# A change to a kernel

A Trainium2 kernel in Tile for eight cores. Each change is traced through the code before it is run; then its result is given, and at the end why.

## The reference

~~~python
import jax, jax.numpy as jnp
from jax import lax
import numpy as np
D_MODEL = 1024
BATCH = 1
SEQ = 512
DEPTH = 2
N_A_LAYERS = DEPTH // 2
N_B_LAYERS = DEPTH - N_A_LAYERS
FOX_HEADS = 16
FOX_HEAD_DIM = D_MODEL // FOX_HEADS
FOX_WIDTH = FOX_HEADS * FOX_HEAD_DIM
FOX_IN_COLS = 3 * FOX_WIDTH + FOX_HEADS
MLA_HEADS = 8
QK_NOPE_DIM = 128
QK_ROPE_DIM = 64
V_HEAD_DIM = 128
Q_LORA_RANK = 384
KV_LORA_RANK = 256
ROPE_BASE = 10000.0
D_FF = 4 * D_MODEL
Q_BLOCK = 128
EPS = 1e-6
kernel_name = "yoco_fox_mla_hybrid"
def rms_norm(x, g):
    xf = x.astype(jnp.float32)
    y = xf * lax.rsqrt(jnp.mean(xf * xf, axis=-1, keepdims=True) + EPS)
    return (y * g.astype(jnp.float32)).astype(x.dtype)
def sq_relu_mlp(h, w_up, w_down):
    return jnp.square(jax.nn.relu(h @ w_up)) @ w_down
def rope_tables(seq_len, dim):
    inv = 1.0 / (ROPE_BASE ** (jnp.arange(0, dim, 2, dtype=jnp.float32) / dim))
    ang = jnp.arange(seq_len, dtype=jnp.float32)[:, None] * inv[None, :]
    return jnp.cos(ang), jnp.sin(ang)
def apply_rope(t, cos, sin):
    cos = cos.astype(t.dtype)
    sin = sin.astype(t.dtype)
    half = t.shape[-1] // 2
    t1, t2 = t[..., :half], t[..., half:]
    return jnp.concatenate([t1 * cos - t2 * sin, t2 * cos + t1 * sin], axis=-1)
def causal_block_attention(logits_fn, q_parts, v):
    B, S = v.shape[0], v.shape[1]
    nb = S // Q_BLOCK
    blocks = tuple(jnp.moveaxis(t.reshape((B, nb, Q_BLOCK) + t.shape[2:]), 1, 0) for t in q_parts)
    kpos = jnp.arange(S)
    def one_block(args):
        i, qb = args
        logits = logits_fn(qb)
        qpos = i * Q_BLOCK + jnp.arange(Q_BLOCK)
        logits = jnp.where(kpos[None, :] <= qpos[:, None], logits, -jnp.inf)
        p = jax.nn.softmax(logits, axis=-1).astype(v.dtype)
        return jnp.einsum('bhqk,bkhd->bqhd', p, v)
    out = lax.map(one_block, (jnp.arange(nb), blocks))
    return jnp.moveaxis(out, 0, 1).reshape((B, S) + out.shape[3:])
def fox_mixer(h, w_in, b_f, w_out):
    B, S, _ = h.shape
    proj = h @ w_in
    q = proj[..., :FOX_WIDTH].reshape(B, S, FOX_HEADS, FOX_HEAD_DIM)
    k = proj[..., FOX_WIDTH:2 * FOX_WIDTH].reshape(B, S, FOX_HEADS, FOX_HEAD_DIM)
    v = proj[..., 2 * FOX_WIDTH:3 * FOX_WIDTH].reshape(B, S, FOX_HEADS, FOX_HEAD_DIM)
    f_logit = proj[..., 3 * FOX_WIDTH:].astype(jnp.float32) + b_f.astype(jnp.float32)
    cum = jnp.cumsum(jax.nn.log_sigmoid(f_logit), axis=1)
    c_keys = jnp.transpose(cum, (0, 2, 1))
    scale = FOX_HEAD_DIM ** -0.5
    def logits_fn(qb):
        q_blk, c_blk = qb
        s = jnp.einsum('bqhd,bkhd->bhqk', q_blk, k, preferred_element_type=jnp.float32) * scale
        return s + jnp.transpose(c_blk, (0, 2, 1))[..., None] - c_keys[:, :, None, :]
    ctx = causal_block_attention(logits_fn, (q, cum), v)
    return ctx.reshape(B, S, FOX_WIDTH) @ w_out
def mla_shared_kv(stream, kv_norm_g, w_kv_a, kv_a_norm_g, w_kv_b, cos, sin):
    B, S, _ = stream.shape
    src = rms_norm(stream, kv_norm_g)
    kv_a = src @ w_kv_a
    c_kv = rms_norm(kv_a[..., :KV_LORA_RANK], kv_a_norm_g)
    k_rope = apply_rope(kv_a[..., KV_LORA_RANK:], cos, sin)
    kv_b = (c_kv @ w_kv_b).reshape(B, S, MLA_HEADS, QK_NOPE_DIM + V_HEAD_DIM)
    k_nope = kv_b[..., :QK_NOPE_DIM]
    v = kv_b[..., QK_NOPE_DIM:]
    return k_nope, k_rope, v
def mla_mixer(h, w_q_a, q_a_norm_g, w_q_b, w_out, k_nope, k_rope, v, cos, sin):
    B, S, _ = h.shape
    c_q = rms_norm(h @ w_q_a, q_a_norm_g)
    q = (c_q @ w_q_b).reshape(B, S, MLA_HEADS, QK_NOPE_DIM + QK_ROPE_DIM)
    q_nope = q[..., :QK_NOPE_DIM]
    q_rope = apply_rope(q[..., QK_NOPE_DIM:], cos[:, None, :], sin[:, None, :])
    scale = (QK_NOPE_DIM + QK_ROPE_DIM) ** -0.5
    def logits_fn(qb):
        qn, qr = qb
        s = jnp.einsum('bqhd,bkhd->bhqk', qn, k_nope, preferred_element_type=jnp.float32)
        s = s + jnp.einsum('bqhr,bkr->bhqk', qr, k_rope, preferred_element_type=jnp.float32)
        return s * scale
    ctx = causal_block_attention(logits_fn, (q_nope, q_rope), v)
    return ctx.reshape(B, S, MLA_HEADS * V_HEAD_DIM) @ w_out
def setup_float32(seed: int = 0) -> dict:
    key = jax.random.key(0)
    ks = jax.random.split(key, 24)
    def w(k, shape, fan_in):
        return jax.random.normal(k, shape, jnp.float32) * (fan_in ** -0.5)
    def gain(k, shape):
        return 1.0 + 0.02 * jax.random.normal(k, shape, jnp.float32)
    return {
        "x": jax.random.normal(ks[0], (BATCH, SEQ, D_MODEL), jnp.float32),
        "norm_mix_g": gain(ks[1], (DEPTH, D_MODEL)),
        "norm_ffn_g": gain(ks[2], (DEPTH, D_MODEL)),
        "fox_w_in": w(ks[3], (N_A_LAYERS, D_MODEL, FOX_IN_COLS), D_MODEL),
        "fox_b_f": 1.0 + 0.1 * jax.random.normal(ks[4], (N_A_LAYERS, FOX_HEADS), jnp.float32),
        "fox_w_out": w(ks[5], (N_A_LAYERS, FOX_WIDTH, D_MODEL), FOX_WIDTH),
        "kv_norm_g": gain(ks[6], (D_MODEL,)),
        "mla_w_kv_a": w(ks[7], (D_MODEL, KV_LORA_RANK + QK_ROPE_DIM), D_MODEL),
        "mla_kv_a_norm_g": gain(ks[8], (KV_LORA_RANK,)),
        "mla_w_kv_b": w(ks[9], (KV_LORA_RANK, MLA_HEADS * (QK_NOPE_DIM + V_HEAD_DIM)), KV_LORA_RANK),
        "mla_w_q_a": w(ks[10], (N_B_LAYERS, D_MODEL, Q_LORA_RANK), D_MODEL),
        "mla_q_a_norm_g": gain(ks[11], (N_B_LAYERS, Q_LORA_RANK)),
        "mla_w_q_b": w(ks[12], (N_B_LAYERS, Q_LORA_RANK, MLA_HEADS * (QK_NOPE_DIM + QK_ROPE_DIM)), Q_LORA_RANK),
        "mla_w_out": w(ks[13], (N_B_LAYERS, MLA_HEADS * V_HEAD_DIM, D_MODEL), MLA_HEADS * V_HEAD_DIM),
        "ffn_w_up": w(ks[14], (DEPTH, D_MODEL, D_FF), D_MODEL),
        "ffn_w_down": w(ks[15], (DEPTH, D_FF, D_MODEL), D_FF),
        "final_norm_g": gain(ks[16], (D_MODEL,)),
    }
def reference_float32(x, norm_mix_g, norm_ffn_g, fox_w_in, fox_b_f, fox_w_out, kv_norm_g,
              mla_w_kv_a, mla_kv_a_norm_g, mla_w_kv_b, mla_w_q_a, mla_q_a_norm_g,
              mla_w_q_b, mla_w_out, ffn_w_up, ffn_w_down, final_norm_g):
    S = x.shape[1]
    cos, sin = rope_tables(S, QK_ROPE_DIM)
    k_nope = k_rope = v_shared = None
    for layer in range(DEPTH):
        h = rms_norm(x, norm_mix_g[layer])
        if layer < N_A_LAYERS:
            x = x + fox_mixer(h, fox_w_in[layer], fox_b_f[layer], fox_w_out[layer])
        else:
            b = layer - N_A_LAYERS
            x = x + mla_mixer(h, mla_w_q_a[b], mla_q_a_norm_g[b], mla_w_q_b[b], mla_w_out[b],
                              k_nope, k_rope, v_shared, cos, sin)
        x = x + sq_relu_mlp(rms_norm(x, norm_ffn_g[layer]), ffn_w_up[layer], ffn_w_down[layer])
        if layer == N_A_LAYERS - 1:
            k_nope, k_rope, v_shared = mla_shared_kv(x, kv_norm_g, mla_w_kv_a, mla_kv_a_norm_g,
                                                     mla_w_kv_b, cos, sin)
    return rms_norm(x, final_norm_g)
_drawn_inputs = setup_float32
def setup_float32(seed=0):
    import zlib
    import numpy as np
    out = dict(_drawn_inputs(seed))
    spreads = {}
    factors = {'norm_mix_g': 3.684,
     'kv_norm_g': 8.0,
     'mla_kv_a_norm_g': 8.0,
     'mla_q_a_norm_g': 8.0,
     'final_norm_g': 2.848}
    for name, (base, spread) in spreads.items():
        noise = np.random.default_rng([zlib.crc32(name.encode()), seed]).standard_normal(out[name].shape)
        drawn = base * np.exp(spread * noise) if base else spread * noise
        out[name] = __import__('jax').numpy.asarray(drawn.astype(out[name].dtype))
    for name, factor in factors.items():
        out[name] = (out[name] * factor).astype(out[name].dtype)
    return out
def setup_inputs():
    return {k: jnp.asarray(v).astype(jnp.bfloat16) for k, v in setup_float32(0).items()}
def reference(**inputs):
    out = reference_float32(**{k: v.astype(jnp.float32) for k, v in inputs.items()})
    return jax.tree.map(lambda v: v.astype(jnp.bfloat16), out)
~~~

## The kernel

This version passes the check below.

~~~python
import numpy as np
import concourse.bass as bass
from concourse import mybir
BF = mybir.dt.bfloat16
F32 = mybir.dt.float32
FP = mybir.dt.float16
A = mybir.ActivationFunctionType
OP = mybir.AluOpType
AX = mybir.AxisListType
G = [list(range(8))]
T = 512
SIZES = (256, 256)
OFF = tuple(sum(SIZES[:i]) for i in range(len(SIZES)))
NS = len(SIZES)
EPS = 1e-6
NEG = -1e30
C8 = ("core_a", "core_b", "hbm")
def input_shard_spec():
    return {
        "fox_b_f": (None, C8),
        "mla_w_kv_b": (None, C8),
        "mla_w_q_b": (None, None, C8),
        "ffn_w_up": (None, None, C8),
        "ffn_w_down": (None, C8, None),
    }
def _tables():
    inv = 1.0 / (10000.0 ** (np.arange(0, 64, 2, dtype=np.float32) / 64))
    ang = np.arange(T, dtype=np.float32)[:, None] * inv[None, :]
    c, s = np.cos(ang).T.astype(np.float32), np.sin(ang).T.astype(np.float32)
    tcs = np.concatenate([np.concatenate([c] * 4, 0), np.concatenate([s] * 4, 0)], 1)
    tk = np.concatenate([c, c, s, s], 0)
    i = np.arange(128)
    ident = np.eye(128)
    ms = np.where(i[None, :] > i[:, None], NEG, 0.0)
    sel = np.zeros((128, 256))
    sel[0:2, 0:128] = 1
    sel[2:4, 128:256] = 1
    cb = np.concatenate([ms, sel], 1)
    tri = (i[:, None] <= i[None, :]).astype(np.float32)
    return tcs, tk, cb, ident, tri
ENG = {"PE": mybir.EngineType.PE, "ACT": mybir.EngineType.Activation, "DVE": mybir.EngineType.DVE, "SP": mybir.EngineType.SP, "AQ": mybir.EngineType.Activation, "GQ": mybir.EngineType.Pool}
SEM = 130.0
RATE = 331.0
BEGIN = {"PE": 1270.0, "ACT": 1710.0, "DVE": 420.0, "SP": 370.0, "AQ": 370.0, "GQ": 1290.0}
HOLD = 11500.0
CHUNKS = (((4, 2, 2), (4, 2, 2)), ((4, 2, 2), (4, 2, 2)))
PARTS = ((0, 4), (4, 6), (6, 8))
DEPTH = (5000.0, 1500.0)
class View:
    def __init__(self, vt, idx, post=None):
        self.vt, self.idx, self.post = vt, idx, post
        sub = vt.ids[idx[1:]] if len(idx) > 1 else vt.ids
        p = idx[0]
        a, b, _ = p.indices(vt.shape[0])
        self.box = (a, b, int(sub.min()), int(sub.max()) + 1)
        self.n = sub.size
    def f(self, fn):
        return View(self.vt, self.idx, fn)
    def ap(self):
        r = self.vt.real[self.idx]
        return self.post(r) if self.post else r
class VT:
    def __init__(self, pg, shape, dt, tag, name):
        self.shape, self.dt, self.tag, self.name = shape, dt, tag, name
        self.ids = np.arange(int(np.prod(shape[1:]))).reshape(shape[1:])
        self.psum = tag == "ps"
        self.real, self.slot, self.left = None, None, 0
        self.acc = []
    def __getitem__(self, idx):
        return View(self, idx if isinstance(idx, tuple) else (idx,))
def touch(a, b):
    return a[0] < b[1] and b[0] < a[1] and a[2] < b[3] and b[2] < a[3]
class Clock:
    TICK, FULL, HOT, REST, NEED = 3413.3, 1 / 2.4, 1 / 1.95, 1 / 1.2, 3060.0
    def __init__(self):
        self.cols, self.streak = {}, {}
    def tick(self, t):
        return int((t + 1525.0) // self.TICK)
    def rate(self, k):
        if k not in self.streak:
            self.streak[k] = (self.streak.get(k - 1, 0) + 1) if self.cols.get(k - 1, 0.0) >= self.NEED else 0
        return (self.REST, self.FULL)[self.streak[k]] if self.streak[k] < 2 else self.HOT
    def run(self, t, cols, floor):
        left = cols
        while left > 0:
            k = self.tick(t)
            r = self.rate(k)
            end = (k + 1) * self.TICK - 1525.0
            n = min(left, max((end - t) / r, 1.0))
            self.cols[k] = self.cols.get(k, 0.0) + n
            left -= n
            t += n * r
        return t + floor
    def behind(self, t):
        k = self.tick(t)
        part = (t + 1525.0) / self.TICK - k
        return self.cols.get(k, 0.0) < self.NEED * min(1.3, 0.2 + 1.6 * part)
class Op:
    __slots__ = ("engs", "cost", "emit", "preds", "succs", "lat", "prio", "npred", "ready", "vts", "start", "end", "eng", "names", "gate", "bonus", "xfer", "wait", "idx", "stage", "cols", "extra")
class Program:
    def __init__(self, tc, sb, pp, counts):
        self.tc, self.sb, self.pp, self.counts = tc, sb, pp, counts
        self.ops = []
        self.n = 0
        self.stage = ""
        self.dests, self.cc, self.pushes = [], None, 0
        self.look, self.gap = LOOK
        self.bonus, self.after, self.tune, self.late, self.filler = {}, {}, {}, {}, None
    def tile(self, shape, dt, nm, tag=None):
        self.n += 1
        return VT(self, list(shape), dt, tag or nm + f"_{self.n}", f"{nm}_{self.n}")
    def op(self, engs, cost, emit, reads, writes, lat=SEM, xfer=0.0, cols=0.0, wait=700.0, extra=0.0):
        o = Op()
        o.engs = engs if isinstance(engs, tuple) else (engs,)
        o.cost = cost if isinstance(cost, dict) else {e: cost for e in o.engs}
        o.cols, o.wait, o.extra = cols, wait, extra
        o.emit, o.lat, o.xfer, o.stage = emit, lat, xfer, self.stage
        o.preds, o.succs, o.gate, o.names = {}, {}, None, []
        o.vts = list(dict.fromkeys(v.vt for v in reads + writes))
        o.idx = len(self.ops)
        for v in reads:
            for w, box, other in v.vt.acc:
                if w and touch(box, v.box):
                    o.preds[other] = 1
        for v in writes:
            for w, box, other in v.vt.acc:
                if touch(box, v.box):
                    o.preds[other] = 1
        o.preds.pop(o, None)
        for v in writes:
            b = v.box
            v.vt.acc = [(w, x, q) for w, x, q in v.vt.acc if not (b[0] <= x[0] and x[1] <= b[1] and b[2] <= x[2] and x[3] <= b[3])]
            v.vt.acc.append((True, b, o))
        for v in reads:
            v.vt.acc.append((False, v.box, o))
        for p in o.preds:
            p.succs[o] = 1
        self.ops.append(o)
        return o
    def schedule(self):
        level, prio = {}, {}
        for o in self.ops:
            for v in o.vts:
                v.slot, v.left = None, 0
        for o in reversed(self.ops):
            for v in o.vts:
                v.left += 1
            c = min(o.cost.values()) + o.lat + o.xfer
            level[o] = c + max((level[s] for s in o.succs), default=0.0)
            o.prio = max(level[o] + self.bonus.get(o.stage, 0.0) + self.tune.get(o.idx, 0.0), max((s.prio for s in o.succs), default=-1e9) + 1.0)
            o.npred, o.ready, o.start = len(o.preds), max(self.after.get(o.stage, 0.0), self.late.get(o.idx, 0.0)), None
        engs = sorted({e for o in self.ops for e in o.engs})
        free = {e: BEGIN[e] for e in engs}
        link = 0.0
        clock = Clock()
        slots = {k: [0.0] * n for k, n in self.counts.items()}
        waiting = [o for o in self.ops if o.npred == 0]
        order, t = [], 0.0
        todo = len(self.ops)
        dense = sum(o.engs[0] == "PE" for o in self.ops)
        while todo:
            done = later = False
            for e in engs:
                if free[e] > t:
                    continue
                best, alt = None, None
                if e == "SP" and link > t + DEPTH[t > HOLD]:
                    later = True
                    continue
                for o in waiting:
                    if e not in o.engs or o.ready > t:
                        continue
                    if best is not None and o.prio <= best.prio:
                        continue
                    if len(o.engs) > 1:
                        other = [x for x in o.engs if x != e][0]
                        if max(free[other], t) + o.cost[other] < t + o.cost[e]:
                            alt = o
                            continue
                    need = {}
                    for v in o.vts:
                        if v.tag in slots and v.slot is None:
                            need[v.tag] = need.get(v.tag, 0) + 1
                    if any(sum(1 for x in slots[k] if x <= t) < c for k, c in need.items()):
                        continue
                    best = o
                if best is None:
                    continue
                if e in ("PE", "ACT", "DVE"):
                    d = best.cost[e] if e != "PE" else best.cols * 0.5
                    nearer = [o for o in waiting if t < o.ready < t + self.look * d and e in o.engs and o.prio > best.prio + self.gap]
                    if nearer:
                        continue
                o = best
                done = True
                waiting.remove(o)
                for v in sorted(o.vts, key=lambda v: v.name):
                    if v.tag in slots and v.slot is None:
                        k = min((x, i) for i, x in enumerate(slots[v.tag]))[1]
                        v.slot = k
                        slots[v.tag][k] = float("inf")
                o.eng, o.start = e, t
                o.end = clock.run(t, o.cols, o.extra) if e == "PE" else t + o.cost[e]
                free[e] = o.end
                if o.xfer:
                    a = max(link, o.end + o.wait)
                    link = a + o.xfer
                    o.end = link
                    o.gate = a
                for v in o.vts:
                    v.left -= 1
                    if v.left == 0 and v.tag in slots:
                        slots[v.tag][v.slot] = o.end + SEM
                for s in o.succs:
                    s.npred -= 1
                    s.ready = max(s.ready, o.end + (o.lat if e != "PE" or "PE" not in s.engs else 0.0))
                    if s.npred == 0:
                        waiting.append(s)
                order.append(o)
                todo -= 1
                dense -= e == "PE"
            if not done:
                nxt = [free[e] for e in engs if free[e] > t] + [o.ready for o in waiting if o.ready > t]
                nxt += [x for s in slots.values() for x in s if t < x < float("inf")]
                if later:
                    nxt += [x for x in (link - DEPTH[0], link - DEPTH[1]) if x > t]
                nt = min(x for x in nxt if x > t)
                if dense and free["PE"] <= t and t > 600.0 and clock.behind(t):
                    f = Op()
                    f.engs, f.eng, f.vts, f.names, f.idx, f.stage, f.gate, f.xfer = ("PE",), "PE", (), None, -1, "fill", None, 0.0
                    f.start, f.end, f.emit, f.cost = t, clock.run(t, 128.0, 0.0), self.filler, {"PE": 60.0}
                    free["PE"] = f.end
                    order.append(f)
                    nt = min(nt, f.end)
                t = nt
        self.order = order
        self.length = max(o.end for o in order)
        return order
    def issue(self, hold):
        for v in self.dests:
            v.real = self.sb.tile(v.shape, v.dt, name=v.name)
        with self.tc.collective(replica_groups=G, shared_outs=[v.real[:] for v in self.dests], sems=self.pushes) as cc:
            self.cc = cc
            self._issue(hold)
    def _issue(self, hold):
        ends = sorted(((o.end, o.idx, o) for o in self.order if o.eng in ("PE", "ACT", "DVE") and o.names is not None))
        with self.tc.manual_schedule(engines=set(ENG.values())):
            for o in self.order:
                for v in sorted(o.vts, key=lambda v: v.name):
                    if v.real is None:
                        pool = self.pp if v.psum else self.sb
                        tag = f"{v.tag}{v.slot}" if v.slot is not None else v.tag
                        v.real = pool.tile(v.shape, v.dt, name=v.name, tag=tag, bufs=1)
                r = o.emit(o.eng)
                o.names = [i.ins.name for i in r]
                if o.eng == "SP" and o.start > hold:
                    early = [x for x in ends if x[0] < o.start and x[2].names]
                    if early:
                        self.tc.add_manual_dep(r[0].ins, early[-1][2].names[-1], mybir.DependencyInfo(mybir.DependencyClass.Sync, mybir.DependencyReason.SCHED_ONLY), reason="load after")
BONUS = {'x00': 950000.0, 'first': 900000.0, 'x0': 400000.0, 'w0': 350000.0, 'w1': 291450.0, 'w2': 209120.0, 'w3': 137760.0, 'x1': 131300.0, 'hT.0': 179450.0, 'qkv.0': 138400.0, 'fin': -100000.0, 'hT.1': 48270.0, 'qkv.1': -1160.0, 'fox.0': -74900.0, 'fox.1': -13580.0, 'out0.0': -17960.0, 'out0.1': -42830.0, 'up0.0': 6460.0, 'up0.1': 3660.0, 'down0.0': 13550.0, 'down0.1': -21170.0, 'mla.0': -44740.0, 'up1.0': 20440.0, 'up1.1': 7140.0, 'out1.0': -22790.0, 'out1.1': 16160.0, 'fold': -8930.0, 'down1.1': -23170.0, 'mla.1': -15270.0, 'attn.1': -29100.0, 'final.1': 10910.0, 'down1.0': -37070.0, 'attn.0': 15090.0, 'final.0': 1300.0}
LOOK = (0.6, 3000.0)
TUNE = {}
LATE = {}
AFTER = {"gc": 14500.0, "xres.0": 15000.0, "xres.1": 20000.0, "fin": 45000.0, "fold": 15000.0}
def kernel(tc, ins, outs):
    nc = tc.nc
    import ml_dtypes
    t_cs, t_k, t_cb, t_id, t_tri = _tables()
    d_cs = nc.inline_tensor(t_cs, "tab_cs")
    d_k = nc.inline_tensor(t_k, "tab_k")
    d_cb = nc.inline_tensor(t_cb.astype(ml_dtypes.bfloat16), "tab_cb")
    d_id = nc.inline_tensor(t_id.astype(ml_dtypes.bfloat16), "tab_id")
    d_tri = nc.inline_tensor(t_tri, "tab_tri")
    with tc.sbuf_pool(name="sb", bufs=1) as sb, tc.psum_pool(name="ps", bufs=1) as pp:
        _build(tc, nc, ins, outs, sb, pp, d_cs, d_k, d_cb, d_id, d_tri)
def _build(tc, nc, ins, outs, sb, pp, d_cs, d_k, d_cb, d_id, d_tri):
    counts = {"ps": 7, "ab": 2, "wa": 1, "xin": 8, "hT": 1, "dg": 2, "pt": 4, "pf": 4, "sqb": 4, "t1": 4, "wo": 1, "ta": 4, "sq": 3}
    alias = {"ya": "wo", "wout": "wo", "part": "xin", "wdn1": "hT", "t2": "t1", "wup1": "wa", "wq": "xin", "wk": "xin", "wv": "xin", "junk": "xin"}
    pg = Program(tc, sb, pp, counts)
    E = {"ACT": nc.scalar, "DVE": nc.vector}
    def t(shape, dt=BF, nm="t"):
        tag = alias.get(nm, nm)
        return pg.tile(shape, dt, nm, tag if tag in counts else None)
    def ps(shape=(128, 512), dt=F32):
        return pg.tile(shape, dt, "ps", "ps")
    def w16(v):
        return v.vt.dt != F32 and not v.vt.psum
    def pe(items, rate=1.0):
        cost, reads, writes, cols, extra, last = 0.0, [], [], 0.0, 0.0, 128
        for out, l, r, st, sp in items:
            c = max(59.0, r.n) * (4.0 if r.vt.dt == F32 else 1.0) * rate
            k = l.box[1] - l.box[0]
            extra += 100.0 if last != k else 0.0
            last = k
            c *= 0.5 if k == 64 else 1.0
            cols += c
            cost += c * 0.5
            reads += [l, r]
            writes.append(out)
        def emit(_):
            res = []
            for out, l, r, st, sp in items:
                if sp is None:
                    res.append(nc.tensor.transpose(out.ap(), l.ap(), r.ap()))
                else:
                    res.append(nc.tensor.matmul(out.ap(), l.ap(), r.ap(), start=st, stop=sp))
            return res
        return pg.op("PE", cost + extra, emit, reads, writes, cols=cols, extra=extra)
    def acc(out, pairs, first=True, last=True):
        n = len(pairs)
        return [(out, l, r, first and i == 0, last and i == n - 1) for i, (l, r) in enumerate(pairs)]
    def acost(src, n, ptr):
        return 53 + 0.83 * n + 93 * ptr + (0 if src.vt.psum else 93)
    def act(out, in_, func, scale=1.0, bias=0.0, accum=None):
        reads = [in_] + [x for x in (scale, bias) if isinstance(x, View)]
        ptr = len(reads) - 1 + (accum is not None)
        def emit(_):
            kw = {}
            if accum is not None:
                kw["accum_out"] = accum.ap()
            if not (isinstance(bias, float) and bias == 0.0):
                kw["bias"] = bias.ap() if isinstance(bias, View) else bias
            if not (isinstance(scale, float) and scale == 1.0):
                kw["scale"] = scale.ap() if isinstance(scale, View) else scale
            return [nc.scalar.activation(out.ap(), in_.ap(), func, **kw)]
        return pg.op("ACT", acost(in_, in_.n, ptr), emit, reads, [out] + ([accum] if accum is not None else []))
    def vcost(out, srcs, n, four):
        if any(s.vt.psum for s in srcs):
            f = 0.52 if all(s.vt.dt != F32 for s in srcs) and len(srcs) == 1 else 1.04
            return 65 + f * n
        if all(w16(s) for s in srcs) and w16(out):
            return 68 + (0.26 if four else 0.52) * n
        return 68 + 1.04 * n
    def ts(out, in0, s1, s2=None, op0=OP.mult, op1=None):
        reads = [in0] + [x for x in (s1, s2) if isinstance(x, View)]
        def emit(_):
            a = s1.ap() if isinstance(s1, View) else s1
            b = s2.ap() if isinstance(s2, View) else s2
            kw = dict(op0=op0)
            if op1 is not None:
                kw["op1"] = op1
            return [nc.vector.tensor_scalar(out.ap(), in0.ap(), a, b, **kw)]
        return pg.op("DVE", vcost(out, [in0], in0.n, True) + 60, emit, reads, [out])
    def tt(out, in0, in1, op):
        return pg.op("DVE", vcost(out, [in0, in1], out.n, False), lambda _: [nc.vector.tensor_tensor(out.ap(), in0.ap(), in1.ap(), op=op)], [in0, in1], [out])
    def stt(out, in0, sc, in1, op0, op1):
        reads = [in0, in1] + ([sc] if isinstance(sc, View) else [])
        return pg.op("DVE", 65 + 1.04 * out.n, lambda _: [nc.vector.scalar_tensor_tensor(out.ap(), in0.ap(), sc.ap() if isinstance(sc, View) else sc, in1.ap(), op0=op0, op1=op1)], reads, [out])
    def copy(out, in_, scale=None, engs=("ACT", "DVE")):
        ptr = isinstance(scale, View)
        reads = [in_] + ([scale] if ptr else [])
        def emit(e):
            o, i = out.ap(), in_.ap()
            s = scale.ap() if ptr else scale
            if e == "ACT":
                return [nc.scalar.copy(o, i) if s is None else nc.scalar.activation(o, i, A.Copy, scale=s)]
            return [nc.vector.tensor_copy(o, i) if s is None else nc.vector.tensor_scalar(o, i, s, None, op0=OP.mult)]
        cost = {"ACT": acost(in_, in_.n, ptr), "DVE": vcost(out, [in_], in_.n, True) + (60 if ptr else 0)}
        return pg.op(engs, {e: cost[e] for e in engs}, emit, reads, [out])
    def recip(out, in_):
        return pg.op("DVE", 70 + 6.2 * in_.n, lambda _: [nc.vector.reciprocal(out.ap(), in_.ap())], [in_], [out])
    def rsqrt(out, in_, scale, bias):
        act(out, in_, A.Ln, scale=scale, bias=bias)
        act(out, out, A.Exp, scale=-0.5)
    def load(out, src, eng="SP", nbytes=None, slow=1.0):
        e = {"SP": nc.sync, "GQ": nc.gpsimd, "AQ": nc.scalar}[eng]
        b = nbytes or (out.box[1] - out.box[0]) * out.n * (4 if out.vt.dt == F32 else 2)
        return pg.op(eng, 440.0 if eng == "GQ" else 400.0, lambda _: [e.dma_start(out=out.ap(), in_=src())], [], [out], lat=930.0, xfer=b / RATE * slow, wait=1150.0 if eng == "GQ" else 650.0)
    PUSH = {"ag": (8, dict(repeat="R p k n -> S p k R n")),
            "a2a": (1, dict(rearrange="R p (S n) -> S p R n")),
            "red": (1, dict(rearrange="R p m (S n) -> S p R m n")),
            "gat": (8, dict(repeat="R p f -> S p R f"))}
    def exch(kind, out, src):
        i = pg.pushes
        pg.pushes += 1
        out = out if isinstance(out, View) else out[:]
        if out.vt not in pg.dests:
            pg.dests.append(out.vt)
        mul, kw = PUSH[kind]
        b = mul * (src.box[1] - src.box[0]) * src.n * 2
        def emit(_):
            cc = pg.cc
            inc = cc.remote_dma_broadcast_einops(out.ap(), src.ap(), remote_sem=cc.sems[i], **kw)
            cc.wait_inc(cc.sems[i], inc, acquire=[out.ap()])
            return []
        return pg.op("GQ", 150.0, emit, [src], [out], lat=750.0, xfer=b / RATE)
    x = ins["x"]
    wi = ins["fox_w_in"]
    nc.scalar.preload_act_table_set("natural_log_exp_and_others")
    box = {}
    def get_pid():
        if "pid" not in box:
            box["pid"] = nc.sync.partition_id()
        return box["pid"]
    xin = [t([128, 1024], BF, "xin") for _ in range(4)]
    cb = t([128, 384], BF, "cb")
    idb = t([128, 128], BF, "idb")
    one = t([128, 128], BF, "one")
    onef = t([128, 128], F32, "onef")
    identb, maskS, ones = idb[:], cb[:, 0:128], one[:]
    for dst in (one, onef):
        pg.op("DVE", 100, lambda _, d=dst: [nc.vector.memset(d[:].ap(), 1.0)], [], [dst[:]])
    gro0 = t([8, 128], BF, "gro0")
    bfb = t([128, 2], BF, "bfb")
    id16 = t([128, 128], FP, "id16")
    tri = t([128, 128], F32, "tri")
    gro = t([45, 128], BF, "gro")
    pg.stage = "first"
    load(idb[:], lambda: d_id[:, :])
    load(gro0[:], lambda: ins["norm_mix_g"][0].rearrange("(k p) -> k p", p=128))
    pg.stage = "tab"
    load(bfb[:], lambda: ins["fox_b_f"][0, :].partition_broadcast(128), "GQ")
    load(cb[:], lambda: d_cb[:, :], "GQ")
    load(tri[:], lambda: d_tri[:, :], "GQ")
    copy(id16[:], idb[:], engs=("DVE",))
    r = 0
    goff = {}
    for nm, key, l in (("ffn0", "norm_ffn_g", 0), ("mix1", "norm_mix_g", 1), ("kv", "kv_norm_g", None),
                       ("kva", "mla_kv_a_norm_g", None), ("qa", "mla_q_a_norm_g", 0),
                       ("ffn1", "norm_ffn_g", 1), ("fin", "final_norm_g", None)):
        src = ins[key][l] if l is not None else ins[key][:]
        k = src.shape[0] // 128
        load(gro[r:r + k, :], lambda src=src: src.rearrange("(k p) -> k p", p=128), "GQ")
        goff[nm] = r
        r += k
    def load_x(i):
        load(xin[i][:], lambda: x[0, i * 128:(i + 1) * 128, :])
    pg.stage = "x00"
    load_x(0)
    pg.stage = "x0"
    load_x(1)
    pg.stage = "w0"
    w_q = t([128, 8, 128], BF, "wq")
    w_k = t([128, 8, 128], BF, "wk")
    w_v = t([128, 8, 128], BF, "wv")
    w_f = t([128, 8, 2], BF, "wf")
    def load_w(dst, off, n, slow):
        load(dst, lambda: wi[0, :, bass.ds(get_pid() * n + off, n)].rearrange("(k p) c -> p k c", p=128), slow=slow)
    load_w(w_f[:], 3072, 2, 36.0)
    pg.stage = "w1"
    load_w(w_q[:], 0, 128, 1.9)
    pg.stage = "w2"
    load_w(w_k[:], 1024, 128, 1.9)
    pg.stage = "w3"
    load_w(w_v[:], 2048, 128, 1.9)
    pg.stage = "x1"
    load_x(2)
    load_x(3)
    pg.stage = "load"
    xown = []
    for s in range(NS):
        n = SIZES[s] // 8
        xown.append(t([n, 1024], BF, "xown"))
        load(xown[s][:], lambda s=s, n=n: x[0, bass.ds(get_pid() * n + OFF[s], n), :])
    def wload(src, K, C, nm):
        w = t([128, K, C], BF, nm)
        step = max(1, 1024 // C)
        for k in range(0, K, step):
            k2 = min(K, k + step)
            load(w[:, k:k2, :], lambda k=k, k2=k2: src[k * 128:k2 * 128, :].rearrange("(k p) c -> p k c", p=128))
        return w
    w_out, w_up, w_dn = [None, None], [None, None], [None, None]
    w_out[0] = wload(ins["fox_w_out"][0], 8, 1024, "wout")
    w_up[0] = wload(ins["ffn_w_up"][0], 8, 512, "wup0")
    w_dn[0] = wload(ins["ffn_w_down"][0], 4, 1024, "wdn0")
    w_a = t([128, 8, 704], BF, "wa")
    for k in range(0, 8, 2):
        load(w_a[:, k:k + 2, 0:384], lambda k=k: ins["mla_w_q_a"][0, k * 128:k * 128 + 256, :].rearrange("(k p) c -> p k c", p=128), slow=1.02)
    for k in range(0, 8, 2):
        load(w_a[:, k:k + 2, 384:704], lambda k=k: ins["mla_w_kv_a"][k * 128:k * 128 + 256, :].rearrange("(k p) c -> p k c", p=128), slow=1.02)
    w_qb = t([128, 3, 192], BF, "wqb")
    load(w_qb[:], lambda: ins["mla_w_q_b"][0].rearrange("(k p) c -> p k c", p=128), slow=1.8)
    w_kvb = t([128, 2, 256], BF, "wkvb")
    load(w_kvb[:], lambda: ins["mla_w_kv_b"][:, :].rearrange("(k p) c -> p k c", p=128))
    cs = t([128, 2 * T], F32, "cs")
    tabk = [t([128, SIZES[s] // 8], F32, "tabk") for s in range(NS)]
    load(cs[:], lambda: d_cs[:, :])
    for s in range(NS):
        n = SIZES[s] // 8
        load(tabk[s][:], lambda s=s, n=n: d_k[:, bass.ds(get_pid() * n + OFF[s], n)])
    w_out[1] = wload(ins["mla_w_out"][0], 8, 1024, "wout")
    w_up[1] = wload(ins["ffn_w_up"][1], 8, 512, "wup1")
    hT = t([128, 8, T], FP, "hT")
    epst = t([128, 1], F32, "eps")
    pg.op("DVE", 60, lambda _: [nc.vector.memset(epst[:].ap(), EPS)], [], [epst[:]])
    warm = pp.tile([128, 128], F32, name="warm", tag="warm", bufs=1)
    def filler(_):
        return [nc.tensor.matmul(warm[:], one.real[:], one.real[:], start=True, stop=True) for _ in range(1)]
    pg.filler = filler
    gp0 = ps((128, 8))
    pe([(gp0[:], gro0[:], idb[0:8, 0:8], True, True)])
    gc0 = t([128, 8], F32, "gc0")
    copy(gc0[:], gp0[:], engs=("DVE",))
    gc = t([128, 45], F32, "gc")
    pg.stage = "gc"
    gps = ps((128, 45))
    pe([(gps[:], gro[:], idb[0:45, 0:45], True, True)])
    copy(gc[:], gps[:])
    pg.stage = "load"
    def g(nm, k):
        return gc[:, goff[nm] + k:goff[nm] + k + 1]
    rs = t([128, 4], F32, "rs")
    rB = t([128, T], F32, "rB")
    qT = t([128, T], FP, "qT")
    kT = t([128, T], FP, "kT")
    vt = t([128, 4, 128], FP, "vt")
    fl = t([128, 4, 2], F32, "fl")
    nls = t([128, 4, 2], F32, "nls")
    pre = t([128, 5, 2], F32, "pre")
    pg.op("DVE", 60, lambda _: [nc.vector.memset(pre[:].ap(), 0.0)], [], [pre[:]])
    chl = t([128, 4, 2, 2], BF, "chl")
    crow = t([128, T], BF, "crow")
    pg.op("DVE", 200, lambda _: [nc.vector.memset(crow[:].ap(), 0.0)], [], [crow[:]])
    def dims(s):
        ts_ = SIZES[s]
        return ts_, ts_ // 8, ts_ // 128, OFF[s], OFF[s] + ts_, OFF[s] // 128, (OFF[s] + ts_) // 128
    def prep(s):
        TS, N, NQ, a, b, q0, q1 = dims(s)
        tps = [ps((128, 4, TS), BF) for _ in range(2)]
        for j in range(NQ):
            for hf in range(2):
                pe([(tps[hf][:, k, j * 128:(j + 1) * 128], xin[q0 + j][:, (hf * 4 + k) * 128:(hf * 4 + k + 1) * 128], identb, True, None) for k in range(4)])
        pg.stage = f"hT.{s}"
        for kk in range(8):
            copy(hT[:, kk, a:b], tps[kk // 4][:, kk % 4, :], gc0[:, kk:kk + 1], engs=("ACT",) if kk // 4 else ("DVE",))
        pg.stage = f"qkv.{s}"
        for j in range(NQ):
            i = q0 + j
            junk = t([128, 1024], FP, "junk")
            act(junk[:], xin[i][:], A.Square, accum=rs[:, i:i + 1])
        rsl = rs[:, q0:q1]
        rsqrt(rsl, rsl, 1.0 / 1024, epst[:])
        rp = ps((128, TS))
        for j in range(NQ):
            i = q0 + j
            dg = t([128, 128], F32, "dg")
            ts(dg[:], identb, rs[:, i:i + 1])
            pe([(rp[:, j * 128:(j + 1) * 128], onef[:], dg[:], True, True)])
        copy(rB[:, a:b], rp[:])
    def qkv(s):
        TS, N, NQ, a, b, q0, q1 = dims(s)
        fp = ps((128, NQ, 2))
        for i in range(q0, q1):
            pe(acc(fp[:, i - q0, :], [(hT[:, k, i * 128:(i + 1) * 128], w_f[:, k, :]) for k in range(8)]))
            stt(fl[:, i, :], fp[:, i - q0, :], rs[:, i:i + 1], bfb[:], OP.mult, OP.add)
        fa = t([128, NQ, 2], F32, "fa")
        fe = t([128, NQ, 2], F32, "fe")
        fn = t([128, NQ, 2], F32, "fn")
        act(fa[:], fl[:, q0:q1, :], A.Abs)
        act(fe[:], fa[:], A.Exp, scale=-1.0)
        act(fe[:], fe[:], A.Ln, bias=1.0)
        ts(fn[:], fl[:, q0:q1, :], 0.0, op0=OP.min)
        tt(nls[:, q0:q1, :], fe[:], fn[:], OP.subtract)
        for i in range(q0, q1):
            tt(pre[:, i + 1, :], pre[:, i, :], nls[:, i, :], OP.add)
        cp = ps((128, NQ, 2))
        pe(acc(cp[:], [(onef[:], pre[:, q0:q1, :]), (tri[:], nls[:, q0:q1, :])]))
        copy(chl[:, q0:q1, :, 0], cp[:], engs=("DVE",))
        tt(chl[:, q0:q1, :, 1], cp[:], chl[:, q0:q1, :, 0], OP.subtract)
        rp = ps((4, TS))
        pe([(rp[:, (i - q0) * 128:(i - q0 + 1) * 128], chl[:, i, :, :].f(lambda a: a.rearrange("p h l -> p (h l)")), identb, True, True) for i in range(q0, q1)])
        copy(crow[0:4, a:b], rp[:])
        qp = ps((128, TS))
        pe(acc(qp[:], [(w_q[:, k, :], hT[:, k, a:b]) for k in range(8)]))
        stt(qT[:, a:b], qp[:], 0.125, rB[:, a:b], OP.mult, OP.mult)
        kp = ps((128, TS))
        pe(acc(kp[:], [(w_k[:, k, :], hT[:, k, a:b]) for k in range(8)]))
        tt(kT[:, a:b], kp[:], rB[:, a:b], OP.mult)
        for i in range(q0, q1):
            vp = ps((128, 128))
            pe(acc(vp[:], [(hT[:, k, i * 128:(i + 1) * 128], w_v[:, k, :]) for k in range(8)]))
            copy(vt[:, i, :], vp[:], rs[:, i:i + 1])
    def softmax_t(sp, kw):
        nm = t([128, 1], F32, "m")
        pg.op("DVE", 65 + 1.04 * kw, lambda _: [nc.vector.reduce_max(nm[:].ap(), sp.ap(), axis=AX.X, negate=True)], [sp], [nm[:]])
        den = t([128, 1], F32, "den")
        pf = t([128, kw], FP, "pf")
        act(pf[:], sp, A.Exp, bias=nm[:, 0:1], accum=den[:])
        recip(den[:], den[:])
        ts(pf[:], pf[:], den[:, 0:1])
        tp = ps((128, kw), FP)
        pe([(tp[:, j * 128:(j + 1) * 128], pf[:, j * 128:(j + 1) * 128], id16[:], True, None) for j in range(kw // 128)])
        pt = t([128, kw], FP, "pt")
        copy(pt[:], tp[:])
        return pt
    def fox_attn(s):
        TS, N, NQ, a, b, q0, q1 = dims(s)
        ctx = t([128, TS], FP, "ctx")
        for i in range(q0, q1):
            kw = (i + 1) * 128
            qs = slice(i * 128, (i + 1) * 128)
            hps = (slice(0, 64), slice(64, 128))
            sps = [ps(), ps()]
            pe([(sps[h][:, 0:kw], qT[hps[h], qs], kT[hps[h], 0:kw], True, False) for h in range(2)]
               + [(sps[h][:, 0:kw], cb[:, 128 + h * 128:256 + h * 128], crow[:, 0:kw], False, False) for h in range(2)]
               + [(sps[h][:, i * 128:kw], identb, maskS, False, True) for h in range(2)])
            pts = [softmax_t(sps[h][:, 0:kw], kw) for h in range(2)]
            nd = ps((128, 128))
            its = [acc(nd[h * 64:h * 64 + 64, :], [(vt[:, j, h * 64:h * 64 + 64], pts[h][:, j * 128:(j + 1) * 128]) for j in range(i + 1)]) for h in range(2)]
            pe([x for pr in zip(*its) for x in pr], 0.5)
            copy(ctx[:, (i - q0) * 128:(i - q0 + 1) * 128], nd[:])
        return ctx
    xres = []
    for s in range(NS):
        n = SIZES[s] // 8
        xp = ps((128, 8, n), BF)
        pg.stage = f"xres.{s}"
        pe([(xp[:, k, :], xown[s][:, k * 128:(k + 1) * 128], idb[0:n, 0:n], True, None) for k in range(8)])
        xres.append(t([128, 8, n], F32, "xres"))
        copy(xres[s][:], xp[:])
    def out_proj(s, l, ctxs, res):
        TS, N, NQ, a, b, q0, q1 = dims(s)
        cg = t([128, 8, N], FP, "cg")
        exch("a2a", cg, ctxs[:])
        op = ps((128, 8, N))
        x1 = t([128, 8, N], F32, "x1")
        x1b = t([128, 8, N], BF, "x1b")
        o = goff[f"ffn{l}"]
        xgs = [t([128, hi - lo, 8, N], BF, "xg") for lo, hi in PARTS]
        for xg, (lo, hi) in zip(xgs, PARTS):
            pe([x for m in range(lo, hi) for x in acc(op[:, m, :], [(w_out[l][:, k, m * 128:(m + 1) * 128], cg[:, k, :]) for k in range(8)])])
            ms_ = slice(lo, hi)
            tt(x1[:, ms_, :], op[:, ms_, :], res[:, ms_, :], OP.add)
            tt(x1b[:, ms_, :], x1[:, ms_, :], gc[:, o + lo:o + hi].f(lambda a, w=hi - lo: a.unsqueeze(2).to_broadcast([128, w, N])), OP.mult)
            exch("ag", xg, x1b[:, ms_, :])
        sq = t([128, 8, N], BF, "sq")
        act(sq[:], x1[:], A.Square)
        ssp = ps((128, N))
        pe(acc(ssp[:], [(ones, sq[:, k, :]) for k in range(8)]))
        st = {"x1": x1, "xg": xgs}
        ms = st["ms"] = t([128, N], F32, "ms")
        ts(ms[:], ssp[:], 1.0 / 1024, EPS, OP.mult, OP.add)
        if l == 0:
            r2 = st["r2"] = t([128, N], F32, "r2")
            recip(r2[:], ms[:])
            r1 = t([128, N], F32, "r1")
            r3 = st["r3"] = t([128, N], F32, "r3")
            x1n = st["x1n"] = t([128, 8, N], F32, "x1n")
            rsqrt(r1[:], ms[:], 1.0, 0.0)
            tt(r3[:], r1[:], r2[:], OP.mult)
            tt(x1n[:], x1[:], bc(r1, 8, N), OP.mult)
        else:
            x1m = st["x1m"] = t([128, 8, N], F32, "x1m")
            tt(x1m[:], x1[:], bc(ms, 8, N), OP.mult)
            em2 = st["em2"] = t([128, N], F32, "em2")
            stt(em2[:], ms[:], EPS * 1024 / 128, ms[:], OP.mult, OP.mult)
        return st
    def bc(v, n, w):
        return v[:].f(lambda a: a.unsqueeze(1).to_broadcast([128, n, w]))
    def ffn_up(s, l, st):
        TS, N, NQ, a, b, q0, q1 = dims(s)
        ab = st["ab"] = t([128, 4, TS], BF, "ab")
        for m in range(4):
            up = ps((128, TS))
            for xg, (lo, hi) in zip(st["xg"], PARTS):
                pe(acc(up[:], [(w_up[l][:, k, m * 128:(m + 1) * 128], xg[:, k - lo, :, :].f(lambda a: a.rearrange("p r n -> p (r n)"))) for k in range(lo, hi)], lo == 0, hi == 8))
            sq = t([128, TS], BF, "sqb")
            act(sq[:], up[:], A.Square)
            stt(ab[:, m, :], up[:], 0.0, sq[:], OP.is_gt, OP.mult)
    def ffn_down(s, l, st):
        TS, N, NQ, a, b, q0, q1 = dims(s)
        st["red"] = []
        off = 0
        for CM in CHUNKS[l][s]:
            part = t([128, CM, TS], BF, "part")
            for mp in range(CM // 2):
                dp = ps((128, 2, TS))
                for mm in range(2):
                    m = off + mp * 2 + mm
                    pe(acc(dp[:, mm, :], [(w_dn[l][:, k, m * 128:(m + 1) * 128], st["ab"][:, k, :]) for k in range(4)]))
                copy(part[:, mp * 2:mp * 2 + 2, :], dp[:])
            rd = t([128, 8, CM, N], BF, "rd")
            exch("red", rd, part[:])
            st["red"].append((rd, off, CM))
            off += CM
    w_af = t([128, 8, 768], FP, "waf")
    w_qf = t([128, 3, 384], FP, "wqf")
    w_kf = t([128, 2, 256], FP, "wkf")
    def folds():
        for k in range(8):
            copy(w_af[:, k, 0:384], w_a[:, k, 0:384], g("mix1", k))
            copy(w_af[:, k, 384:704], w_a[:, k, 384:704], g("kv", k))
        copy(w_af[:, :, 736:768], w_af[:, :, 640:672], engs=("DVE",))
        copy(w_af[:, :, 704:736], w_af[:, :, 672:704], -1.0, engs=("DVE",))
        for k in range(3):
            copy(w_qf[:, k, 0:192], w_qb[:, k, :], g("qa", k))
        for k in range(2):
            copy(w_kf[:, k, :], w_kvb[:, k, :], g("kva", k))
        copy(w_qf[:, :, 192:256], w_qf[:, :, 128:192], engs=("DVE",))
        for o in (256, 320):
            copy(w_qf[:, :, o:o + 32], w_qf[:, :, 160:192], -1.0, engs=("DVE",))
            copy(w_qf[:, :, o + 32:o + 64], w_qf[:, :, 128:160], engs=("DVE",))
    gd = t([128, 8, 128], BF, "gd")
    def fold_fin():
        for k in range(8):
            copy(gd[:, k, :], identb, g("fin", k))
    qn = t([128, T], FP, "qn")
    q2 = t([128, T], FP, "q2")
    kn = t([128, T], FP, "kn")
    kr = t([128, T], FP, "kr")
    mv = t([128, 4, 128], FP, "mv")
    mscale = float(192 ** -0.5)
    def total(st, c, N):
        rd, off, CM = st["red"][c]
        sm = ps((128, CM, N))
        pe(acc(sm[:], [(identb, rd[:, i, :, :]) for i in range(8)]))
        return sm
    def mla_a(s, st):
        TS, N, NQ, a, b, q0, q1 = dims(s)
        x2b = t([128, 8, N], FP, "x2b")
        x2 = st["x2"] = t([128, 8, N], F32, "x2")
        ssp = ps((128, N))
        zp = ps((128, 6, N))
        sq = t([128, 8, N], BF, "sq")
        for c, (_, off, CM) in enumerate(st["red"]):
            zits = []
            rd = total(st, c, N)
            sl = slice(off, off + CM)
            ta = t([128, CM, N], F32, "ta")
            tt(ta[:], rd[:], bc(st["r3"], CM, N), OP.mult)
            tt(x2b[:, sl, :], ta[:], st["x1n"][:, sl, :], OP.add)
            act(sq[:, sl, :], x2b[:, sl, :], A.Square)
            tb = t([128, CM, N], F32, "ta")
            tt(tb[:], rd[:], bc(st["r2"], CM, N), OP.mult)
            tt(x2[:, sl, :], tb[:], st["x1"][:, sl, :], OP.add)
            for m in range(6):
                zits += [(zp[:, m, :], w_af[:, k, m * 128:(m + 1) * 128], x2b[:, k, :], k == 0 and m == 0, k == 7 and m == 5) for k in range(off, off + CM)]
            pe(zits)
        pe(acc(ssp[:], [(ones, sq[:, k, :]) for k in range(8)]))
        zsq = t([128, 5, N], BF, "zsq")
        act(zsq[:], zp[:, 0:5, :], A.Square)
        e = t([128, N], F32, "e")
        em = t([128, N], F32, "em")
        rk = t([128, N], F32, "rk")
        ts(em[:], st["ms"][:], EPS)
        stt(e[:], ssp[:], 1.0 / 1024, em[:], OP.mult, OP.add)
        rsqrt(rk[:], e[:], 1.0, 0.0)
        e2 = t([128, N], F32, "e2")
        ts(e2[:], e[:], EPS)
        tt(rk[:], rk[:], tabk[s][:], OP.mult)
        rp = ps((128, 2, N))
        pe(acc(rp[:, 0, :], [(ones, zsq[:, m, :]) for m in range(3)]) + acc(rp[:, 1, :], [(ones, zsq[:, 3 + m, :]) for m in range(2)]))
        rr = t([128, 2, N], F32, "rr")
        stt(rr[:, 0, :], rp[:, 0, :], 1.0 / 384, e2[:], OP.mult, OP.add)
        stt(rr[:, 1, :], rp[:, 1, :], 1.0 / 256, e2[:], OP.mult, OP.add)
        rsqrt(rr[:], rr[:], 1.0, 0.0)
        zn = t([128, 6, N], FP, "zn")
        tt(zn[:, 5, :], zp[:, 5, :], rk[:], OP.mult)
        zgq, zgk = (t([128, 3, 8, N], FP, "zg") for _ in range(2))
        tt(zn[:, 0:3, :], zp[:, 0:3, :], rr[:, 0:1, :].f(lambda a: a.to_broadcast([128, 3, N])), OP.mult)
        exch("ag", zgq, zn[:, 0:3, :])
        tt(zn[:, 3:5, :], zp[:, 3:5, :], rr[:, 1:2, :].f(lambda a: a.to_broadcast([128, 2, N])), OP.mult)
        exch("ag", zgk, zn[:, 3:6, :])
        st["zg"] = (zgq, zgk)
    def mla_b(s, st):
        TS, N, NQ, a, b, q0, q1 = dims(s)
        def zf(k, lo=0, hi=TS):
            v = st["zg"][k // 3][:, k % 3, :, :]
            return View(v.vt, v.idx, lambda a: a.rearrange("p r n -> p (r n)")[:, lo:hi])
        def zn_(k, lo, hi):
            v = zf(k, lo, hi)
            v.n = hi - lo
            return v
        copy(kr[:, a:b], zf(5))
        pr = ps((128, TS))
        po = ps((128, TS))
        pe(acc(pr[:], [(w_qf[:, k, 128:256], zf(k)) for k in range(3)]))
        pe(acc(po[:], [(w_qf[:, k, 256:384], zf(k)) for k in range(3)]))
        t1 = t([128, TS], F32, "t1")
        t2 = t([128, TS], F32, "t2")
        stt(t1[:], pr[:], mscale, cs[:, a:b], OP.mult, OP.mult)
        stt(t2[:], po[:], mscale, cs[:, T + a:T + b], OP.mult, OP.mult)
        tt(q2[:, a:b], t1[:], t2[:], OP.add)
        pk = ps((128, TS))
        pe(acc(pk[:], [(w_kf[:, k, 0:128], zf(3 + k)) for k in range(2)]))
        copy(kn[:, a:b], pk[:])
        pn = ps((128, TS))
        pe(acc(pn[:], [(w_qf[:, k, 0:128], zf(k)) for k in range(3)]))
        copy(qn[:, a:b], pn[:], mscale)
        pv = ps((128, NQ, 128))
        pe([x for j in range(NQ) for x in acc(pv[:, j, :], [(zn_(3 + k, j * 128, (j + 1) * 128), w_kf[:, k, 128:256]) for k in range(2)])])
        copy(mv[:, q0:q1, :], pv[:])
    def mla_attn(s):
        TS, N, NQ, a, b, q0, q1 = dims(s)
        c2 = t([128, TS], FP, "ctx2")
        for i in range(q0, q1):
            kw = (i + 1) * 128
            qs = slice(i * 128, (i + 1) * 128)
            sp = ps()
            pe([(sp[:, 0:kw], qn[:, qs], kn[:, 0:kw], True, False),
                (sp[:, 0:kw], q2[:, qs], kr[:, 0:kw], False, False),
                (sp[:, i * 128:kw], identb, maskS, False, True)])
            pt = softmax_t(sp[:, 0:kw], kw)
            nd = ps((128, 128))
            pe(acc(nd[:], [(mv[:, j, :], pt[:, j * 128:(j + 1) * 128]) for j in range(i + 1)]))
            copy(c2[:, i * 128 - a:kw - a], nd[:])
        return c2
    def final(s, st):
        TS, N, NQ, a, b, q0, q1 = dims(s)
        u = t([128, 8, N], BF, "x4b")
        sq = t([128, 8, N], BF, "sq")
        yps = [ps((128, 128)) for _ in range(2)]
        sp = ps((128, 8))
        for c, (_, off, CM) in enumerate(st["red"]):
            sl = slice(off, off + CM)
            tt(u[:, sl, :], total(st, c, N)[:], st["x1m"][:, sl, :], OP.add)
            act(sq[:, sl, :], u[:, sl, :], A.Square)
            pe([(yps[k % 2][k // 2 * 32:k // 2 * 32 + N, :], u[:, k, :], gd[:, k, :], True, True) for k in range(off, off + CM)])
            pe([(sp[q * 32:q * 32 + N, 0:1], sq[:, k, :], one[:, 0:1], k == 0, False) for k in range(off, off + CM) for q in range(4)], 0.25)
        pe([(sp[q * 32:q * 32 + N, 0:1], st["em2"][:], onef[:, 0:1], False, True) for q in range(4)], 0.25)
        rf = t([128, 1], F32, "rf")
        rsqrt(rf[:], sp[:, 0:1], 1.0 / 1024, 0.0)
        y = t([128, 256], BF, "y")
        copy(y[:, 0:128], yps[0][:], rf[:, 0:1], engs=("ACT",))
        copy(y[:, 128:256], yps[1][:], rf[:, 0:1], engs=("DVE",))
        ya = t([128, 8, 256], BF, "yg")
        for h in range(2):
            exch("gat", ya[h * 64:h * 64 + 64, :, :], y[h * 64:h * 64 + 64, :])
        for q in range(4):
            dst = outs[0][0, a:b, q * 256:(q + 1) * 256].rearrange("(r p) f -> p r f", p=N)
            pg.op("SP", 700.0, lambda _, q=q, dst=dst: [nc.sync.dma_start(out=dst, in_=ya[q * 32:q * 32 + N, :, :].ap())], [ya[q * 32:q * 32 + N, :, :]], [], lat=1000.0, xfer=TS * 512 / RATE)
    w_dn[1] = wload(ins["ffn_w_down"][1], 4, 1024, "wdn1")
    for s in range(NS):
        pg.stage = f"qkv.{s}"
        prep(s)
        qkv(s)
    pg.stage = "fold"
    folds()
    pg.stage = "fin"
    fold_fin()
    sts = []
    def stage(nm, s):
        pg.stage = f"{nm}.{s}"
    for s in range(NS):
        stage("fox", s)
        ctx = fox_attn(s)
        stage("out0", s)
        st = out_proj(s, 0, ctx, xres[s])
        stage("up0", s)
        ffn_up(s, 0, st)
        stage("down0", s)
        ffn_down(s, 0, st)
        stage("mla", s)
        mla_a(s, st)
        mla_b(s, st)
        sts.append(st)
    for s in range(NS):
        stage("attn", s)
        c2 = mla_attn(s)
        stage("out1", s)
        st = out_proj(s, 1, c2, sts[s]["x2"])
        stage("up1", s)
        ffn_up(s, 1, st)
        stage("down1", s)
        ffn_down(s, 1, st)
        stage("final", s)
        final(s, st)
    pg.bonus, pg.after, pg.tune, pg.late = BONUS, AFTER, TUNE, LATE
    pg.schedule()
    pg.issue(HOLD)
~~~

## The check

Each version is built for the chip and then run in the instruction-level simulator with its race detector on. The run must end, and the outputs must be finite and agree with the reference within bounds. A version can fail by a data race, a semaphore race, a deadlock, NaN or inf, wrong values, a read of memory that it has not written, or a refusal by the build. The simulator fills memory that was never written with NaN and refuses most reads of bytes that still belong to an earlier tile. Tile gives a tile its slot at its first write; tiles of one tag take their slots in the order in which the code first writes them, while other ready work may be reordered; a deadlock over slots is found when the kernel is built. The race detector takes semaphore waits and drains, with what follows from them, as order. Queue order serves between TensorE's matmuls and transposes, except in the row-tile case below; on another engine it does not order a compute instruction's write after an earlier compute instruction's read, whatever the distance. It also counts as data races, when nothing orders them, two engines on one PSUM bank and 32-partition quadrant, reads included; two matmuls from different row tiles of one tiling mode into one bank and quadrant; and two Pool instructions in which different Q7 cores both read or both write the same 16 partitions, the cores being counted from each operand's start partition. A wait on an engine's compute instruction covers its earlier compute instructions. Most reads of SBUF or PSUM bytes last written under another tensor's name are refused, padding included.

## Change 1, to the kernel above

~~~diff
--- before.py
+++ after.py
@@ -630,20 +630,13 @@
         st = {"x1": x1, "xg": xgs}
         ms = st["ms"] = t([128, N], F32, "ms")
         ts(ms[:], ssp[:], 1.0 / 1024, EPS, OP.mult, OP.add)
+        x1m = st["x1m"] = t([128, 8, N], F32, "x1m")
+        tt(x1m[:], x1[:], bc(ms, 8, N), OP.mult)
+        em2 = st["em2"] = t([128, N], F32, "em2")
+        stt(em2[:], ms[:], EPS * (1024 / 128 if l else 1), ms[:], OP.mult, OP.mult)
         if l == 0:
             r2 = st["r2"] = t([128, N], F32, "r2")
             recip(r2[:], ms[:])
-            r1 = t([128, N], F32, "r1")
-            r3 = st["r3"] = t([128, N], F32, "r3")
-            x1n = st["x1n"] = t([128, 8, N], F32, "x1n")
-            rsqrt(r1[:], ms[:], 1.0, 0.0)
-            tt(r3[:], r1[:], r2[:], OP.mult)
-            tt(x1n[:], x1[:], bc(r1, 8, N), OP.mult)
-        else:
-            x1m = st["x1m"] = t([128, 8, N], F32, "x1m")
-            tt(x1m[:], x1[:], bc(ms, 8, N), OP.mult)
-            em2 = st["em2"] = t([128, N], F32, "em2")
-            stt(em2[:], ms[:], EPS * 1024 / 128, ms[:], OP.mult, OP.mult)
         return st
     def bc(v, n, w):
         return v[:].f(lambda a: a.unsqueeze(1).to_broadcast([128, n, w]))
@@ -707,7 +700,7 @@
         return sm
     def mla_a(s, st):
         TS, N, NQ, a, b, q0, q1 = dims(s)
-        x2b = t([128, 8, N], FP, "x2b")
+        x2b = t([128, 8, N], BF, "x2b")
         x2 = st["x2"] = t([128, 8, N], F32, "x2")
         ssp = ps((128, N))
         zp = ps((128, 6, N))
@@ -716,9 +709,7 @@
             zits = []
             rd = total(st, c, N)
             sl = slice(off, off + CM)
-            ta = t([128, CM, N], F32, "ta")
-            tt(ta[:], rd[:], bc(st["r3"], CM, N), OP.mult)
-            tt(x2b[:, sl, :], ta[:], st["x1n"][:, sl, :], OP.add)
+            tt(x2b[:, sl, :], rd[:], st["x1m"][:, sl, :], OP.add)
             act(sq[:, sl, :], x2b[:, sl, :], A.Square)
             tb = t([128, CM, N], F32, "ta")
             tt(tb[:], rd[:], bc(st["r2"], CM, N), OP.mult)
@@ -730,10 +721,8 @@
         zsq = t([128, 5, N], BF, "zsq")
         act(zsq[:], zp[:, 0:5, :], A.Square)
         e = t([128, N], F32, "e")
-        em = t([128, N], F32, "em")
         rk = t([128, N], F32, "rk")
-        ts(em[:], st["ms"][:], EPS)
-        stt(e[:], ssp[:], 1.0 / 1024, em[:], OP.mult, OP.add)
+        stt(e[:], ssp[:], 1.0 / 1024, st["em2"][:], OP.mult, OP.add)
         rsqrt(rk[:], e[:], 1.0, 0.0)
         e2 = t([128, N], F32, "e2")
         ts(e2[:], e[:], EPS)
~~~

### Trace

1. The diff, hunk by hunk.
 - `out_proj`: `x1m` and `em2` are now built for both layers. `r1`, `r3`, `x1n`, one `rsqrt` and two DVE products go for `l == 0`. The factor in `em2` becomes `EPS * (1024 / 128 if l else 1)`.
 - `mla_a`, head: `x2b` goes from FP to BF, shape [128, 8, 32].
 - `mla_a`, chunk loop: a `ta` tile and a two-op form become one `tt` from the PSUM tile `rd` and `x1m`.
 - `mla_a`, tail: `em` is dropped and `e` reads `st["em2"]`.

2. Algebra of the first hunk. For `l == 0`, `xg` carries x1·g without its norm, so `up` is sqrt(ms) too large. `ab` is its squared relu, so `rd` is ms times the true FFN output. The old line gave `x2b` = rd·ms^-1.5 + x1·ms^-0.5 = x2·ms^-0.5. The new one gives rd + x1·ms = ms·x2. Is the common per-token factor removed later? `e` is mean(x2b²) + EPS·ms², which is ms²·(mean(x2²) + EPS), the exact scaled form. The old `em` was EPS·ms where EPS/ms belonged, so the new epsilon is the truer one. `rk` = e^-0.5 cancels ms for the rope rows. `e2` = EPS·e goes into `rr`, which norms z by its own mean square plus EPS·e, so ms cancels there too. `x2` still comes from `rd`·`r2` + `x1`, and `r2` is still written for `l == 0`. The algebra holds.

3. Layer 1. `EPS * (1024 / 128 if l else 1)` is 8·EPS at l = 1, equal to the old `EPS * 1024 / 128`. `x1m` is read by `final` as before. Nothing moves there.

4. Names and first reads. `x1m` is written whole by `tt(x1m[:], x1[:], bc(ms, 8, N), ...)` in `out_proj`, before `mla_a` reads `st["x1m"][:, sl, :]`. `em2` is written whole before `stt(e[:], ssp[:], ...)`. Do any readers of the removed keys survive? `r3` and `x1n` had their only uses in the replaced lines, and `r1` was local. `ms` stays in `st`, now unread by `mla_a`. No KeyError and no unwritten byte follows.

5. Chunks by hand. CHUNKS[0][s] is (4, 2, 2), so `off` runs 0, 4, 6 and the slices are 0:4, 4:6, 6:8. Each chunk writes its slice of `x2b`, then its `zits` read k in `range(off, off + CM)`. First trip k = 0..3 with start only at k = 0, m = 0; middle k = 4, 5; last k = 6, 7 with stop at k = 7, m = 5. Each k is written before it is read. `zp` is one bank of 6·32·4 = 768 bytes and its flag pattern is unchanged: one start clears the bank's bits, and each later m overwrites on first touch.

6. Operand legality. The new `tt` has one PSUM input (`rd`, fp32) and one SBUF input (`x1m`, fp32) and writes BF to SBUF. The Trainium skill's page on PSUM limits VectorE to one PSUM tensor input, and this keeps to it. The `stt` for `e` likewise has only `ssp` in PSUM. `pe(zits)` now pairs FP `w_af` with BF `x2b`; BF with FP pairs already appear in `w_out` with `cg` and in `w_q` with `hT`, both 16-bit, so no new kind of pairing appears.

7. Space and slots. Per half, 1024 + 128 bytes of `x1m` and `em2` replace 1024 + 256 of `x1n`, `r1`, `r3`, and `em`'s 128 go too. `x2b` keeps 512 bytes. The `ta` tag gets three tiles per half instead of six on 4 slots. Each `ps` tile has the same last readers, minus nothing that held it longer. `schedule` recomputes its order, and slots are bound in that same order, so less demand leaves no new cycle in the printed lines.

8. Waits that leave with the removed ops. `tt(ta)` before `tt(x2b)` was a DVE chain. The new `tt` depends directly on the `total` matmuls through `rd` and on `x1m`. The second read of `rd` by `tt(tb...)` is on the same engine, so no second engine meets that bank while it is read. Engines and edges are still formed by `op` and by Tile's tracking. No race appears.

9. Range. With x1 of spread about 3, ms is near 10 and ms·x2 is tens to hundreds, its square about 1e4. BF holds that, and `zsq` as BF holds z². `Ln` gets values well inside fp32. No inf.

10. Precision is the remaining question. BF keeps 8 significant bits, an rms relative rounding near 0.0016, against about 0.0002 for FP. Does anything amplify it? `mla_kv_a_norm_g` and `mla_q_a_norm_g` are scaled by 8, so q and k have spread about 8. `mscale` is 192^-0.5, which puts logits near a spread of 64. A relative error of 0.0016 in both q and k from `x2b` is about 64·0.0016·1.4 = 0.14 in a logit.

11. Is that large beside what was already there? `xg`, `ab`, `sqb` and `part` are BF, giving the FFN term about 0.0034 of itself, roughly 0.0013 of x2 since x1 dominates. The total goes from about 0.0013 to 0.0021, so logit error rises from about 0.12 to 0.19. Queries with two near-tied keys shift probability by several hundredths, and v has spread 8, so context error goes from near 1.1% to near 1.8% rms. Everything downstream of `x2b` (`zn`, `qn`, `kn`, `q2`, `kr`, `mv`, `pf`) is FP to keep this path tight, and the change puts the coarsest rounding at its head. The numeric bound is not printed.

12. Weighing. Structure, space, ordering and epsilon close. The one exposed point is the BF rounding of `x2b` ahead of logits of spread 64, finite but about 1.6 times the former error. The forecast is wrong values by a narrow margin, with a pass quite possible if the bounds are loose.

Verdict before the run: it gives wrong values (chance of passing: 45 in 100).

### Result

The version gave wrong values.

~~~text
AssertionError: relative error 2.232409e-02 > 2e-2
assert 0.02232409218639113 < 0.02
~~~

## Trying a fix

Step 10 names the fault: `x2b` in BF ahead of the sharp logits. The message's relative error 2.232409e-02 against the bound 2e-2 fits that narrow excess. The repair has to restore the FP mantissa at `x2b`, where the rounding enters; the ms-scaled algebra can stay.

~~~diff
--- before.py
+++ after.py
@@ -701,5 +701,5 @@
     def mla_a(s, st):
         TS, N, NQ, a, b, q0, q1 = dims(s)
-        x2b = t([128, 8, N], BF, "x2b")
+        x2b = t([128, 8, N], FP, "x2b")
         x2 = st["x2"] = t([128, 8, N], F32, "x2")
         ssp = ps((128, N))
~~~

FP gives `x2b` three more significand bits, and a common per-token scale does not alter relative rounding, so the error should return to the level of the passing kernel. The new risk is range: ms times x2 is at most some hundreds to low thousands, below 65504, and its square goes to BF `sq`. Bytes, operation costs and slots stay the same. The old margin under 2e-2 is unknown, which leaves a small doubt. Chance of passing: 93 in 100.

The patched version passed the check.

The pass confirms that FP at `x2b` brings the error within 2e-2 and that the `x1m` and `em2` form is accurate enough; it prints no error figure, so the margin stays unknown, and the patched version was not run on a chip. The patch cures the fault. It gives up only the change of dtype (both are 16 bits wide), adds no order and keeps every merged operation. `sq` and `zsq` stay BF, as before the change.

## Why change 1 failed

The rule that decides is the check's bound on the output; the rounding comes from the dtype of the tile that `tt(x2b[:, sl, :], ...)` writes. The kernel before the change was protected by FP on that line. A chip would be harmed too: the Trainium skill's page on VectorE says it computes in FP32, but the BF output tile loses the bits all the same. No chip run exists.

The trace in hindsight. The forecast was right, and step 10 decided it.

Step 10's "an rms relative rounding near 0.0016" holds: a spacing of 2^-7 over sqrt(12) is about 0.0023 at mantissa 1, and over mantissas from 1 to 2 it averages to about 0.0016. FP's "about 0.0002" is an eighth of that, and the logit figure of 0.14 follows from the trace's spreads.

Step 11's 0.0021 and step 12's "about 1.6 times" follow from 0.0016 and the trace's own 0.0013, which is an estimate. Step 11's "Everything downstream" is too wide: `sq` and `zsq` are BF.

Steps 9 and 11 guess spreads and prior error. The result settles the bound, 2e-2, and the pass of the patched version settles the doubts on algebra, slots and FP range in this check.

To carry over. When a rewrite also changes an intermediate from fp16 to bf16, judge that rounding apart from the algebra, following it to the logits: gains of 8 on both q and k give logits of spread about 64, which amplify it.
